# Single gather buffer and one-expert loop steps in the MoE, with the final gain moved, the route tables reordered, and an earlier input load and slab splits

A Trainium2 kernel in raw Bass, reviewed for correctness before it was run.

## The reference

~~~python
import math
import jax, jax.numpy as jnp
from jax import lax
import numpy as np
D_MODEL = 1024
BATCH = 1
SEQ = 1024
DEPTH = 1
HEAD_DIM = 64
N_HEADS = 8
N_KV_HEADS = 2
GQA_GROUP = N_HEADS // N_KV_HEADS
WINDOW = 128
BLOCK = 128
ROT_DIM = HEAD_DIM // 4
ROPE_THETA = 500000.0
ATTN_WIDTH = N_HEADS * HEAD_DIM
KV_WIDTH = N_KV_HEADS * HEAD_DIM
CHUNK = 128
G_GROUPS = 8
G_GROUP_DIM = 64
G_WIDTH = G_GROUPS * G_GROUP_DIM
Q_END = ATTN_WIDTH
K_END = Q_END + KV_WIDTH
V_END = K_END + KV_WIDTH
Z_END = V_END + 2 * G_WIDTH
GA_END = Z_END + D_MODEL
IN_COLS = GA_END + D_MODEL
N_GROUPS = 4
EXPERTS_PER_GROUP = 8
N_EXPERTS = N_GROUPS * EXPERTS_PER_GROUP
TOP_K = 2
D_EXPERT = 512
EPS = 1e-5
NEG_INF = -1e30
kernel_name = "hybrid_swa_sink_chunked_gmlp_hier_moe"
def rms_norm(x, g):
    xf = x.astype(jnp.float32)
    y = xf * lax.rsqrt(jnp.mean(xf * xf, axis=-1, keepdims=True) + EPS)
    return (y * g.astype(jnp.float32)).astype(x.dtype)
def layer_norm(x, g, b):
    xf = x.astype(jnp.float32)
    mu = jnp.mean(xf, axis=-1, keepdims=True)
    var = jnp.mean(jnp.square(xf - mu), axis=-1, keepdims=True)
    y = (xf - mu) * lax.rsqrt(var + EPS)
    return (y * g.astype(jnp.float32) + b.astype(jnp.float32)).astype(x.dtype)
def rope_tables(seq):
    inv_freq = ROPE_THETA ** (-jnp.arange(0, ROT_DIM, 2, dtype=jnp.float32) / ROT_DIM)
    pos = jnp.arange(seq, dtype=jnp.float32)
    ang = pos[:, None] * inv_freq[None, :]
    return jnp.cos(ang), jnp.sin(ang)
def partial_rope(t, cos, sin):
    tr, tp = t[..., :ROT_DIM], t[..., ROT_DIM:]
    t1 = tr[..., :ROT_DIM // 2].astype(jnp.float32)
    t2 = tr[..., ROT_DIM // 2:].astype(jnp.float32)
    c = cos[None, :, None, :]
    s = sin[None, :, None, :]
    rot = jnp.concatenate([t1 * c - t2 * s, t2 * c + t1 * s], axis=-1)
    return jnp.concatenate([rot.astype(t.dtype), tp], axis=-1)
def sliding_window_sink_attention(q, k, v, sinks):
    b, s = q.shape[0], q.shape[1]
    nb = s // BLOCK
    q = q.reshape(b, nb, BLOCK, N_KV_HEADS, GQA_GROUP, HEAD_DIM)
    k = k.reshape(b, nb, BLOCK, N_KV_HEADS, HEAD_DIM)
    v = v.reshape(b, nb, BLOCK, N_KV_HEADS, HEAD_DIM)
    prev = lambda t: jnp.concatenate([jnp.zeros_like(t[:, :1]), t[:, :-1]], axis=1)
    kk = jnp.concatenate([prev(k), k], axis=2)
    vv = jnp.concatenate([prev(v), v], axis=2)
    scores = jnp.einsum("bnqhgd,bnkhd->bnhgqk", q, kk,
                        preferred_element_type=jnp.float32) * (1.0 / math.sqrt(HEAD_DIM))
    qi = jnp.arange(BLOCK)[:, None]
    kj = jnp.arange(2 * BLOCK)[None, :]
    rel = qi + BLOCK - kj
    band = (rel >= 0) & (rel < WINDOW)
    has_prev = (jnp.arange(nb) > 0)[:, None, None] | (kj >= BLOCK)[None]
    valid = band[None] & has_prev
    scores = jnp.where(valid[None, :, None, None], scores, NEG_INF)
    sink = jnp.broadcast_to(
        sinks.astype(jnp.float32).reshape(N_KV_HEADS, GQA_GROUP)[None, None, :, :, None, None],
        scores.shape[:-1] + (1,))
    probs = jax.nn.softmax(jnp.concatenate([scores, sink], axis=-1), axis=-1)[..., :-1]
    out = jnp.einsum("bnhgqk,bnkhd->bnqhgd", probs.astype(vv.dtype), vv)
    return out.reshape(b, s, ATTN_WIDTH)
def chunked_spatial_gating(z, ln_g, ln_b, w_s, b_s):
    b, s = z.shape[0], z.shape[1]
    nc = s // CHUNK
    u, v = z[..., :G_WIDTH], z[..., G_WIDTH:]
    v = layer_norm(v, ln_g, ln_b).reshape(b, nc, CHUNK, G_GROUPS, G_GROUP_DIM)
    causal = jnp.tril(jnp.ones((CHUNK, CHUNK), dtype=w_s.dtype))
    w = w_s * causal[None]
    mixed = jnp.einsum("gqp,bcpgd->bcqgd", w, v) + b_s.T[None, None, :, :, None]
    return u * mixed.reshape(b, s, G_WIDTH)
def hierarchical_moe(h, wg, bg, we, be, w_gate, w_up, w_down):
    b, s, d = h.shape
    t = h.reshape(b * s, d)
    g_logits = (t @ wg).astype(jnp.float32) + bg.astype(jnp.float32)
    g_prob = jax.nn.softmax(g_logits, axis=-1)
    g_sel = jnp.argmax(g_prob, axis=-1)
    g_w = jnp.take_along_axis(g_prob, g_sel[:, None], axis=-1)
    e_logits = ((t @ we).astype(jnp.float32) + be.astype(jnp.float32)).reshape(-1, N_GROUPS, EXPERTS_PER_GROUP)
    e_in_group = jnp.take_along_axis(e_logits, g_sel[:, None, None], axis=1)[:, 0]
    top_logit, top_idx = lax.top_k(e_in_group, TOP_K)
    weights = g_w * jax.nn.softmax(top_logit, axis=-1)
    expert_id = (g_sel[:, None] * EXPERTS_PER_GROUP + top_idx).reshape(-1)
    order = jnp.argsort(expert_id)
    tok = order // TOP_K
    xs = t[tok]
    ws = weights.reshape(-1)[order]
    sizes = jnp.bincount(expert_id, length=N_EXPERTS).astype(jnp.int32)
    hid = jax.nn.silu(lax.ragged_dot(xs, w_gate, sizes)) * lax.ragged_dot(xs, w_up, sizes)
    ys = lax.ragged_dot(hid, w_down, sizes) * ws[:, None].astype(hid.dtype)
    out = jnp.zeros_like(t).at[tok].add(ys.astype(t.dtype))
    return out.reshape(b, s, d)
def setup_inputs(seed: int = 0) -> dict:
    key = jax.random.key(seed)
    ks = jax.random.split(key, 24)
    n = lambda k, shape, scale: jax.random.normal(k, shape, jnp.float32) * scale
    return {
        "x": n(ks[0], (BATCH, SEQ, D_MODEL), 1.0),
        "norm1_g": 1.0 + n(ks[1], (DEPTH, D_MODEL), 0.05),
        "w_in": n(ks[2], (DEPTH, D_MODEL, IN_COLS), D_MODEL ** -0.5),
        "attn_sinks": n(ks[3], (DEPTH, N_HEADS), 1.0),
        "gmlp_ln_g": 1.0 + n(ks[4], (DEPTH, G_WIDTH), 0.05),
        "gmlp_ln_b": n(ks[5], (DEPTH, G_WIDTH), 0.05),
        "gmlp_ws": n(ks[6], (DEPTH, G_GROUPS, CHUNK, CHUNK), CHUNK ** -0.5),
        "gmlp_bs": 1.0 + n(ks[7], (DEPTH, G_GROUPS, CHUNK), 0.1),
        "w_attn_branch": n(ks[8], (DEPTH, ATTN_WIDTH, D_MODEL), ATTN_WIDTH ** -0.5),
        "w_gmlp_branch": n(ks[9], (DEPTH, G_WIDTH, D_MODEL), G_WIDTH ** -0.5),
        "w_out": n(ks[10], (DEPTH, D_MODEL, D_MODEL), D_MODEL ** -0.5),
        "norm2_g": 1.0 + n(ks[11], (DEPTH, D_MODEL), 0.05),
        "router_group_w": n(ks[12], (DEPTH, D_MODEL, N_GROUPS), D_MODEL ** -0.5),
        "router_group_b": n(ks[13], (DEPTH, N_GROUPS), 0.01),
        "router_expert_w": n(ks[14], (DEPTH, D_MODEL, N_EXPERTS), D_MODEL ** -0.5),
        "router_expert_b": n(ks[15], (DEPTH, N_EXPERTS), 0.01),
        "expert_w_gate": n(ks[16], (DEPTH, N_EXPERTS, D_MODEL, D_EXPERT), D_MODEL ** -0.5),
        "expert_w_up": n(ks[17], (DEPTH, N_EXPERTS, D_MODEL, D_EXPERT), D_MODEL ** -0.5),
        "expert_w_down": n(ks[18], (DEPTH, N_EXPERTS, D_EXPERT, D_MODEL), D_EXPERT ** -0.5),
        "final_norm_g": 1.0 + n(ks[19], (D_MODEL,), 0.05),
    }
def reference(x, norm1_g, w_in, attn_sinks, gmlp_ln_g, gmlp_ln_b, gmlp_ws, gmlp_bs,
              w_attn_branch, w_gmlp_branch, w_out, norm2_g, router_group_w, router_group_b,
              router_expert_w, router_expert_b, expert_w_gate, expert_w_up, expert_w_down,
              final_norm_g):
    b, s, _ = x.shape
    cos, sin = rope_tables(s)
    for l in range(DEPTH):
        h = rms_norm(x, norm1_g[l])
        proj = h @ w_in[l]
        q, k, v, z, ga, gg = jnp.split(proj, [Q_END, K_END, V_END, Z_END, GA_END], axis=-1)
        q = partial_rope(q.reshape(b, s, N_HEADS, HEAD_DIM), cos, sin)
        k = partial_rope(k.reshape(b, s, N_KV_HEADS, HEAD_DIM), cos, sin)
        v = v.reshape(b, s, N_KV_HEADS, HEAD_DIM)
        a = sliding_window_sink_attention(q, k, v, attn_sinks[l]) @ w_attn_branch[l]
        g = chunked_spatial_gating(jax.nn.gelu(z), gmlp_ln_g[l], gmlp_ln_b[l],
                                   gmlp_ws[l], gmlp_bs[l]) @ w_gmlp_branch[l]
        mixed = jax.nn.sigmoid(ga) * a + jax.nn.sigmoid(gg) * g
        x = x + mixed @ w_out[l]
        x = x + hierarchical_moe(rms_norm(x, norm2_g[l]), router_group_w[l], router_group_b[l],
                                 router_expert_w[l], router_expert_b[l], expert_w_gate[l],
                                 expert_w_up[l], expert_w_down[l])
    return rms_norm(x, final_norm_g)
_drawn_inputs = setup_inputs
def setup_inputs(seed=0):
    import zlib
    import numpy as np
    out = dict(_drawn_inputs(seed))
    spreads = {}
    factors = {'attn_sinks': 6.922, 'router_group_b': 5.232, 'router_expert_b': 4.779}
    for name, (base, spread) in spreads.items():
        noise = np.random.default_rng([zlib.crc32(name.encode()), seed]).standard_normal(out[name].shape)
        drawn = base * np.exp(spread * noise) if base else spread * noise
        out[name] = __import__('jax').numpy.asarray(drawn.astype(out[name].dtype))
    for name, factor in factors.items():
        out[name] = (out[name] * factor).astype(out[name].dtype)
    return out
~~~

## The kernel before

This version passed the check below.

Parts that the change does not touch are left out, as marked.

~~~python
from contextlib import ExitStack
import numpy as np
import concourse.bass as bass
from concourse import mybir
F32 = mybir.dt.float32
F32R = mybir.dt.float32r
BF16 = mybir.dt.bfloat16
I32 = mybir.dt.int32
ACT = mybir.ActivationFunctionType
ALU = mybir.AluOpType
AX_X = mybir.AxisListType.X
P = 128
SEQ = 1024
D = 1024
KT = D // P
TILES = SEQ // P
HEADS, KV_HEADS, HD = 8, 2, 64
PAIRS = HEADS // KV_HEADS
ROT = HD // 4
QKV = HEADS * HD + 2 * KV_HEADS * HD
GW = 512
GROUPS = 8
# ... lines 23 to 26 left out
IN_COLS = GG0 + D
N_GRP, PER_GRP = 4, 8
NE = N_GRP * PER_GRP
F = 512
EPS = 1e-5
NEG = -1e30
HALF = 512
SLAB = 2048
RAW_SLOTS, SPLIT_SLOTS = 3, 6
MORE_SLOTS = 3
MAX_OVER = 2 * SEQ // P - 1
ITEMS = NE + MAX_OVER
GPAD = 8
LOGITS = GPAD + NE
FAR = 4096
SLAB_A, SLAB_B, SLAB_C0, SLAB_C1, SLAB_E0, SLAB_E1, SLAB_O, SLAB_X = 0, 3, 7, 10, 13, 16, 19, 23
SLAB_WIDE = SLAB_X + 4
SLAB_TAIL = SLAB_X + 6 * NE - 2
SLAB_OVER = SLAB_TAIL + 2
C_ID, C_SLOT, C_TRI, C_COS, C_SIN = 0, 128, 256, 384, 512
C_GROUP, C_IOTA32, C_P, C_TILE, C_J = 640, 672, 704, 705, 713
C_END = C_J + MAX_OVER + 1
M_CAUSAL = 5 * 256
M_END = M_CAUSAL + 128
# ... lines 51 to 79 left out
def wait_apart(eng, sem, count, carrier, more=()):
    for s, c in [(sem, count), *more]:
        wait(eng, s, c)
    if type(count) is not int:
        carrier()
def over_tiles(eng, body, between=(), before_last=None):
    body(0, 0, True, False)
    for work in between[:1]:
# ... lines 88 to 98 left out
def build(nc, x, norm1_g, w_in, attn_sinks, gmlp_ln_g, gmlp_ln_b, gmlp_ws, gmlp_bs, w_attn_branch,
# ... lines 100 to 102 left out
    def scratch(name, cols):
        return nc.dram_tensor(name, (SEQ, cols), F32, kind="Internal").ap()
# ... lines 105 to 130 left out
    with ExitStack() as ctx:
        def sb(name, shape, dt=F32):
            return ctx.enter_context(nc.sbuf_tensor(name, shape, dt))
        def ps(name, shape, dt=F32):
            return ctx.enter_context(nc.psum_tensor(name, shape, dt))
        def sem(name):
            return ctx.enter_context(nc.semaphore(name))
# ... lines 138 to 200 left out
        c_z = [area(arena, 5120, 2 * GW), area(arena, 0, 2 * GW)]
        c_out = area(arena, 1536, 2, HALF)
        c_g = area(arena, 2560, 2, GW)
        o_mix = area(arena, 2560, 2, D)
        late = xgt[:, :, :].rearrange("p k t -> p (k t)")
        o_h2T = area(late, 1024, KT, P)
        o_h2 = area(late, 2048, D)
        o_x = [area(late, 0, D), area(late, 3072, D)]
        o_x2 = area(late, 4096, D)
        e_xs = [area(late, 0, D), area(late, 3072, D)]
        e_y = area(late, 1024, D)
        e_hid = area(late, 2048, F)
        e_sil = area(late, 2560, F)
        gf = wsT[:, :, :].rearrange("p g q -> p (g q)")
        e_hot = area(late, 4096, 512).bitcast(BF16).rearrange("p (i s) -> p i s", i=TILES)
        route = area(late, 5792, ITEMS * TILES * 5 // 2).bitcast(BF16).rearrange("p (m i c) -> p m i c", m=ITEMS, i=TILES)
        pos = area(late, 4608, ITEMS, TILES)
        junk = area(late, 5280, 512).bitcast(BF16)
        passed = area(late, 5280, MAX_OVER + 1, NE)
        chosen = area(late, 6736, TILES * NE // 2).bitcast(BF16).rearrange("p (i e) -> p i e", e=NE)
        csum = area(late, 6864, (TILES + 1) * NE // 2).bitcast(BF16).rearrange("p (i e) -> p i e", e=NE)
        lg = area(late, 7008, 2, LOGITS)
        ev, gmask, hot1 = (area(late, 7088 + NE * n, NE) for n in range(3))
# ... lines 224 to 312 left out
        def raw_slot(base, times):
# ... lines 314 to 320 left out
            return slot, SLAB_WIDE // RAW_SLOTS + (base - SLAB_WIDE - MORE_SLOTS) // wide + 1 + times, wide
        def split_hi(act, base, times=0):
            slot, uses, _ = raw_slot(base, times)
            wait(act, raw_in[slot], uses * 16)
            wait(act, slab_free, base + times * 6 - SPLIT_SLOTS + 1)
            nc.scalar.activation(whi[:, base % SPLIT_SLOTS, :], raw_slots[slot], ACT.Copy).then_inc(hi_conv, 1)
        def split_lo(dve, base, times=0):
            slot, uses, _ = raw_slot(base, times)
            wait(dve, raw_in[slot], uses * 16)
# ... lines 330 to 334 left out
            wait(pe, hi_conv, base + times * 6 + 1)
            wait(pe, lo_conv, base + times * 6 + 1)
        def product(out_ap, hi, lo, base, col, width, k, k_slab, first, last):
            s = base % SPLIT_SLOTS
            at = k_slab * width[0] + col
            wh, wl = whi[:, s, at:at + width[1]], wlo[:, s, at:at + width[1]]
            nc.tensor.matmul(out_ap, hi[:, k, :], wh, start=first, stop=False)
            nc.tensor.matmul(out_ap, hi[:, k, :], wl, start=False, stop=False)
            return nc.tensor.matmul(out_ap, lo[:, k, :], wh, start=False, stop=last)
        block = ctx.enter_context(nc.Block())
        @block.sync
        def _(sp):
            def load(src, base, times=0):
                slot, _, ring = raw_slot(base, times)
                wait(sp, hi_conv, base + times * 6 - ring + 1)
                wait(sp, lo_conv, base + times * 6 - ring + 1)
                dst = raw_slots[slot].rearrange("p (k n) -> p k n", n=src.shape[-1])
                sp.dma_start(dst, src).then_inc(raw_in[slot], 16)
            def expert(w, e, j):
                rows_ = SLAB // w.shape[-1] * P
                return w[0, bass.ds(e, 1), j * rows_:(j + 1) * rows_, :].rearrange("a (k p) n -> p (a k) n", p=P)
            def load_slabs(*numbers):
                for n in numbers:
                    if n < SLAB_X:
                        load(slabs[n], n)
                    else:
                        e, j = (0, n - SLAB_X) if n < SLAB_X + 4 else (1, n - SLAB_X - 4)
                        load(expert((expert_w_gate, expert_w_up)[j // 2], e, j % 2), n)
            def ahead(t):
                return not (type(t) is int and t > TILES - 3)
            sp.dma_start(a_x[:, 0, :], x_rows[0:P, :]).then_inc(x_in[0], 16)
            load_slabs(0, 1)
            sp.dma_start(a_x[:, 1, :], x_rows[P:2 * P, :]).then_inc(x_in[1], 16)
            load_slabs(2)
            sp.dma_start(con[:, P:], consts[:, P:]).then_inc(con_in, 16)
            load_slabs(3, 4, 5)
            def load_qkv(t, u, count):
                wait(sp, qkv_out[u], count)
                sp.dma_start(b_qkv[:, u, :], qkv_d[rows(t), :]).then_inc(qkv_in[u], 16)
            def stage_a(pair, u, first, last):
                t = 2 * pair + u
                if ahead(t):
                    wait(sp, x_turned, t + 1)
                    wait(sp, sq_done, t + 1)
                    sp.dma_start(a_x[:, u, :], x_rows[rows(t + 2), :]).then_inc(x_in[u], 16)
                wait(sp, rope_done, t + 1)
                sp.dma_start(qkv_d[rows(t), :], a_qkv[:, u, :]).then_inc(qkv_out[u], 16)
            def prepare_b():
                load_slabs(6, 7)
                sp.wait_ge(setup_done, 1)
                load_qkv(0, 0, 16)
                load_qkv(1, 1, 16)
            over_tiles(sp, stage_a, before_last=prepare_b)
            load_slabs(8)
            def load_src(c_stage, t, u, pair):
                if c_stage >= 2:
                    wait(sp, g_out[u], 16 * pair + 16)
                else:
                    wait(sp, ao_out[u], 16 * pair + 16)
                sp.dma_start(c_src[u], (g_d if c_stage >= 2 else ao_d)[rows(t), :]).then_inc(src_in[u], 16)
            def load_z(t, u, pair):
                wait(sp, z_out[u], 16 * pair + 16)
                sp.dma_start(c_z[u], z_d[rows(t), :]).then_inc(z_in[u], 16)
            def load_sum(c_stage, t, u, pair):
                wait(sp, gate_out[u], 64 * (c_stage - 2) + 16 * pair + 16)
                col = (c_stage - 2) * HALF
                sp.dma_start(c_z[u][:, 0:HALF], am_d[rows(t), col:col + HALF]).then_inc(am_in[u], 16)
            def stage_b(pair, u, first, last):
                t = 2 * pair + u
                if ahead(t):
# ... lines 405 to 452 left out
            def load_ox(t, u):
                sp.dma_start(o_x[u], x_rows[rows(t), :]).then_inc(ox_in[u], 16)
            load_ox(0, 0)
            for u in range(2):
                sp.wait_ge(gate_out[u], 16 * 16)
            load_ox(1, 1)
            def stage_o(pair, u, first, last):
# ... lines 460 to 470 left out
                wait(sp, h2_done, t + 1)
                sp.dma_start(h2_d[rows(t), :], o_h2).then_inc(h2_out, 16)
            over_tiles(sp, stage_o, before_last=lambda: load_slabs(25, 26, 27))
            def expert_step(e, slabs_of):
# ... lines 475 to 499 left out
        def _(pool):
            def carry(place):
                return lambda: nc.gpsimd.tensor_tensor(scrap[:, place:place + 1], mhalf[:], mhalf[:], ALU.add)
            pool.wait_ge(raw_in[1], 16)
# ... lines 504 to 516 left out
            def stage_a(pair, u, first, last):
                t = 2 * pair + u
                wait_apart(pool, sq_done, t + 1, carry(0))
                inverse_root(meansq[:, u:u + 1], eps_done, t + 1, rstd[:, bass.ds(t, 1)], rstd_done)
            pool.wait_ge(mh_set, 1)
            def set_up():
# ... lines 523 to 528 left out
                causal = m_in[:, M_CAUSAL:M_END].unsqueeze(1).broadcast_to([P, GROUPS, P])
                nc.gpsimd.tensor_tensor(wsT[:], wsT[:], causal, ALU.mult).then_inc(setup_done, 1)
            over_tiles(pool, stage_a, before_last=set_up)
            pool.wait_ge(ws_turned, 1)
            for n, v in enumerate((gmlp_ln_g, gmlp_ln_b)):
                pool.dma_start(chan[:, n, :], v.broadcast_to([P, GW])).then_inc(chan_in, 16)
            def ln_root(pair, u, first, last):
                t = 2 * pair + u
                wait_apart(pool, ln_stat, t + 1, carry(0))
                inverse_root(lnmv[:, u, 1:2], ln_eps, t + 1, lnrs[:, u:u + 1], ln_rstd)
            over_tiles(pool, ln_root)
# ... lines 540 to 545 left out
            def weights(t, u):
                G = nc.gpsimd
                wait_apart(pool, exps_done, t + 1, carry(7))
                pool.drain()
                G.tensor_tensor(wts[:, 0:1], ex[:, u], gsum[:, u], ALU.mult)
# ... lines 551 to 575 left out
            def norm2_root(pair, u, first, last):
                t = 2 * pair + u
                wait_apart(pool, sq2_done, t + 1, carry(0))
                inverse_root(meansq[:, u:u + 1], eps2_done, t + 1, rstd2[:, u:u + 1], rstd2_done)
                if not (type(t) is int and t < 2):
                    weights(t - 2, u)
            over_tiles(pool, norm2_root)
            weights(TILES - 2, 0)
            weights(TILES - 1, 1)
            def one_hot(m, more=()):
                wait_apart(pool, tab_done, m, carry(1), more)
                nc.gpsimd.tensor_copy(e_pos[:], pos[:, bass.ds(m, 1), :].rearrange("p a i -> p (a i)")).then_inc(pos_copied, 1)
                wait_apart(pool, pos_copied, m - 1, carry(2))
                for i in range(TILES):
                    last = nc.gpsimd.tensor_scalar(e_hot[:, i, :], con[:, C_SLOT:C_SLOT + P], e_pos[:, i:i + 1], None, ALU.is_equal)
                last.then_inc(hot_done, 1)
            def gather(m, u, turned):
                wait_apart(pool, tab_read, m + 1, carry(3), [(xs_in, 16 * m)])
                nc.gpsimd.tensor_copy(e_grow[:], e_row[:, bass.ds(m, 1)]).then_inc(row_copied, 1)
                wait_apart(pool, row_copied, m + 1, carry(4), [(xs_turned, turned)])
                nc.gpsimd.indirect_dma_start(
                    out=e_xs[u], out_offset=None, in_=h2_d,
                    in_offset=bass.IndirectOffsetOnAxis(ap=e_grow[:, 0:1], axis=0),
                    bounds_check=SEQ - 1, oob_is_err=False).then_inc(xs_in, 16)
            def scatter(m):
                wait_apart(pool, y_out, 16 * m, carry(5))
                nc.gpsimd.tensor_copy(e_srow[:], e_row[:, bass.ds(m, 1)]).then_inc(srow_copied, 1)
                wait_apart(pool, srow_copied, m + 1, carry(6), [(y_done, m + 1)])
                nc.gpsimd.indirect_dma_start(
                    out=acc_d, out_offset=bass.IndirectOffsetOnAxis(ap=e_srow[:, 0:1], axis=0),
                    in_=e_y, in_offset=None, bounds_check=SEQ - 1, oob_is_err=False,
                    compute_op=ALU.add).then_inc(y_out, 16)
            pool.wait_ge(pos_done, 1)
            pool.wait_ge(h2_out, 16 * TILES)
            pool.wait_ge(acc_out, 16 * TILES)
            gather(0, 0, 0)
            gather(1, 1, 0)
            pool.dma_start(gf, final_norm_g.rearrange("(a n) -> a n", a=1).broadcast_to([P, D])).then_inc(gf_in, 16)
            def step(e, u):
                fixed = type(e) is int
                if not fixed or e + 2 < NE:
                    one_hot(e + 2)
                if not fixed or 2 <= e <= NE + 1:
                    scatter(e - 2)
                if not fixed or e + 2 < NE:
                    gather(e + 2, u, e + 1)
            for e in range(4):
                step(e, e % 2)
            with pool.Fori(2, NE // 2 - 1) as pair:
                for u in range(2):
                    step(2 * pair + u, u)
            for e in range(NE - 2, NE + 2):
                step(e, e % 2)
            pool.wait_ge(over_listed, 1)
            n_over = pool.value_load(over_n[0:1, 0:1], min_val=0, max_val=MAX_OVER)
            with pool.If(n_over > 0):
                with pool.Fori(0, MAX_OVER) as item:
                    with pool.If(n_over > item):
                        one_hot(item + NE, [(over_pos, item + 1)])
                        gather(item + NE, 0, item + NE)
                        scatter(item + NE)
                        pool.drain()
                        wait_apart(pool, y_out, (item + NE + 1) * 16, carry(0))
            pool.drain()
            pool.wait_ge(y_out, 16 * NE)
            nc.gpsimd.tensor_tensor(scrap[:, 0:1], mhalf[:], mhalf[:], ALU.add).then_inc(moe_done, 1)
            for t in range(TILES):
                pool.wait_ge(f_sq, t + 1)
                inverse_root(rstd[:, t:t + 1], f_eps, t + 1, hrstd[:, t:t + 1], f_rstd)
        @block.scalar
        def _(act):
            def carry():
                nc.scalar.activation(scrap_a[:], epsc[:], ACT.Copy)
            act.dma_start(con[:, 0:P], consts[:, 0:P]).then_inc(ident_in, 16)
# ... lines 650 to 654 left out
            def square_a(t, u, pair):
                wait(act, x_in[u], 16 * pair + 16)
                wait(act, rstd_done, t - 1)
                wait(act, sq_done, t)
                nc.scalar.activation(a_junk, a_x[:, u, :], ACT.Square, scale=D ** -0.5,
                                     accum_out=meansq[:, u:u + 1]).then_inc(sq_done, 1)
            square_a(0, 0, 0)
            split_hi(act, 0)
# ... lines 663 to 681 left out
            def copy_ws():
                split_hi(act, 4)
                act.wait_ge(ws_turned, 1)
                nc.scalar.copy(wsT[:, 0:4, :].rearrange("p g q -> p (g q)"), p6[:])
                nc.scalar.copy(wsT[:, 4:8, :].rearrange("p g q -> p (g q)"), p7[:]).then_inc(ws_copied, 1)
            over_tiles(act, stage_a, [lambda: split_hi(act, 3), copy_ws], lambda: split_hi(act, 5))
            def stage_b(pair, u, first, last):
                t = 2 * pair + u
                wait(act, qk_turned, t + 1)
                nc.scalar.copy(b_qT[:, :, :].rearrange("p j t -> p (j t)"), pX[:, 1, :]).then_inc(qT_done, 1)
                def exps(j):
                    n = 4 * t + j
                    wait(act, nmax_done, n + 1)
                    wait(act, p_turned, n - 1)
                    for m in range(KV_HEADS):
                        h = 2 * j + m
                        last_ = nc.scalar.activation(b_p[:, j % 2, 256 * m:256 * m + 256], pA[1][:, j % 2, 256 * m:256 * m + 256],
                                                     ACT.Exp, bias=nmax[:, h:h + 1], scale=HD ** -0.5, accum_out=esum[:, h:h + 1])
                    last_.then_inc(exp_done, 1)
                exps(0)
                if first:
                    split_hi(act, 6)
                exps(1)
                exps(2)
                t_next = 0 if last else t + 1
                stage_half(1, t_next, half_no(1, t + 1, 0), 0)
                exps(3)
                wait(act, sink_arg, t + 1)
                nc.scalar.activation(sinke[:], sinke[:], ACT.Exp).then_inc(sink_exp, 1)
                wait(act, zv_done, t + 1)
                wait(act, z_out[1 - u], 16 * (pair + u))
                if first:
                    act.wait_ge(qkv_out[0], 64)
                    act.wait_ge(qkv_out[1], 64)
                scale = rstd[:, bass.ds(t, 1)]
                nc.scalar.activation(b_z[:, 1, :], pA[0][:, 0, :], ACT.Copy, scale=scale).then_inc(zv_read, 1)
                stage_half(1, t_next, half_no(1, t + 1, 1), 1)
                act.drain()
                wait_apart(act, half_free, half_no(1, t, 1) + 1, carry)
                nc.scalar.activation(b_z[:, 0, :], pA[0][:, 1, :], ACT.Copy, scale=scale).then_inc(act_evac, 1)
            over_tiles(act, stage_b, [lambda: split_hi(act, 7)], lambda: split_hi(act, 8))
            for c_stage in range(4):
                gmlp = c_stage == 0
                base = 8 * c_stage
                half_stage = 2 + c_stage
                def gelu(t, u, pair):
                    wait(act, z_in[u], 16 * pair + 16)
                    nc.scalar.activation(c_z[u], c_z[u], ACT.Gelu_apprx_tanh).then_inc(gelu_done, 1)
                if gmlp:
                    gelu(0, 0, 0)
                def stage_c(pair, u, first, last):
                    t = 2 * pair + u
                    wait(act, src_turned, base + t + 1)
                    nc.scalar.copy(bth[:, :, :].rearrange("p k t -> p (k t)"), pX[:, 0, :]).then_inc(hi_src, 1)
                    if gmlp and first:
                        split_hi(act, 9)
                    if not (last and c_stage == 3):
                        for h in range(2):
                            stage_half(half_stage, 0 if last else t + 1, half_no(half_stage, t + 1, h), h)
# ... lines 741 to 749 left out
            def stage_mix(t, h):
                wait(act, mix_turned, 2 * t + h + 1)
                wait(act, half_free, half_no(6, t, h) - 1)
                nc.scalar.activation(sth[:, 4 * h:4 * h + 4, :].rearrange("p k t -> p (k t)"), pX[:, h, :], ACT.Copy, scale=0.5).then_inc(hi_half, 1)
            stage_mix(0, 0)
            stage_mix(0, 1)
# ... lines 756 to 789 left out
            def stage_xs(m, item=None):
                wait(act, xs_turned, m + 1)
                wait(act, slab_free, before(up_count, m, item))
                nc.scalar.copy(sth[:, 0:4, :].rearrange("p k t -> p (k t)"), pX[:, 0, :])
                nc.scalar.copy(sth[:, 4:8, :].rearrange("p k t -> p (k t)"), pX[:, 1, :]).then_inc(hi_xs, 1)
            def silu(m, item=None):
                wait(act, slab_free, gate_count(m, item))
# ... lines 797 to 807 left out
            stage_xs(0)
            def step(e):
                fixed = type(e) is int
                if not fixed or e >= 2:
# ... lines 812 to 850 left out
        def _(dve):
            V = nc.vector
# ... lines 853 to 858 left out
            def x_to_sbuf(t):
                wait(dve, x_turned, t + 1)
                V.tensor_tensor(xgt[:, :, rows(t)], pX[:, :, :].rearrange("p a (k t) -> p (a k) t", t=P),
                                g1[:].unsqueeze(2).broadcast_to([P, KT, P]), ALU.mult).then_inc(xgt_done, 1)
# ... lines 863 to 875 left out
            def stage_a(pair, u, first, last):
# ... lines 877 to 885 left out
                turn = a_rot[:, 1, :].rearrange("p (h d) -> p h d", d=ROT)
                def table(c0, lo, n):
                    return con[:, bass.ds(t * ROT + c0 + lo, n)].unsqueeze(1).broadcast_to([P, 10, n])
                if first:
# ... lines 890 to 903 left out
            def stage_b(pair, u, first, last):
# ... lines 905 to 918 left out
                                           in1=nsinks[:, 2 * j:2 * j + 2], op0=ALU.mult, op1=ALU.min).then_inc(nmax_done, 1)
                def keep_pT(j):
                    wait(dve, p_turned, 4 * t + j + 1)
                    wait(dve, pv_done, 4 * t + j - 1)
                    if first and j == 1:
                        dve.wait_ge(qkv_out[0], 64)
                    V.tensor_copy(b_pT[:, j % 2, :], (p6, p7)[j % 2][:]).then_inc(pT_done, 1)
                maxima(0)
                maxima(1)
                if first:
                    split_lo(dve, 6)
                keep_pT(0)
                maxima(2)
                keep_pT(1)
                t_next = 0 if last else t + 1
                stage_half(t_next, half_no(1, t + 1, 0), 0)
                maxima(3)
                dve.wait_ge(nmax_done, 4 * t + 4)
                V.tensor_tensor(sinke[:], sinks[:], nmax[:], ALU.add).then_inc(sink_arg, 1)
                keep_pT(2)
# ... lines 939 to 942 left out
                V.reciprocal(rden[:], rden[:])
                keep_pT(3)
                stage_half(t_next, half_no(1, t + 1, 1), 1)
                wait(dve, pv_done, 4 * t + 4)
                wait(dve, ao_out[1 - u], 16 * (pair + u))
                V.tensor_tensor(b_out[:].rearrange("p (m j d) -> p m j d", m=2, d=HD),
                                pX[:, 0, :].rearrange("p (m j d) -> p m j d", m=2, d=HD),
                                rden[:].rearrange("p (j m) -> p m j", m=2).unsqueeze(3).broadcast_to([P, 2, PAIRS, HD]),
                                ALU.mult).then_inc(o_done, 1)
            over_tiles(dve, stage_b, [lambda: split_lo(dve, 7)], lambda: split_lo(dve, 8))
            for c_stage in range(4):
                gmlp, adds = c_stage == 0, c_stage >= 2
                base = 8 * c_stage
                half_stage = 2 + c_stage
                def ln_stats(t, u):
                    wait(dve, gelu_done, t + 1)
                    V.bn_stats(lnst[:], c_z[u][:, GW:2 * GW])
                    dve.drain()
                    V.bn_aggr(lnmv[:, u, :], lnst[:]).then_inc(ln_stat, 1)
# ... lines 962 to 1046 left out
            def stage_o(pair, u, first, last):
# ... lines 1048 to 1050 left out
                    stage_mix(t + 1, 1)
                wait(dve, half_free, half_no(6, t, 1) + 1)
                wait(dve, ox_in[u], 16 * pair + 16)
                wait(dve, acc_out, 16 * t)
                V.tensor_tensor(o_x2, pA[u][:, :, :].rearrange("p a n -> p (a n)"), o_x[u], ALU.add).then_inc(x2_done, 1)
                if not first:
                    keep_logits(t - 1, 1 - u)
                if last:
                    wait(dve, x2_done, t + 1)
                    V.memset(e_xs[0], 0.0)
                    V.memset(e_xs[1], 0.0)
                wait(dve, x2_done, t + 1)
                wait(dve, rstd2_done, t + 1)
                wait(dve, h2_out, 16 * t)
                wait(dve, h2_turned, t)
                V.scalar_tensor_tensor(out=o_h2, in0=o_x2, scalar=rstd2[:, u:u + 1],
                                       in1=chan[:, :, :].rearrange("p a n -> p (a n)"),
                                       op0=ALU.mult, op1=ALU.mult).then_inc(h2_done, 1)
                if not first:
                    choose(t - 1, 1 - u)
            over_tiles(dve, stage_o, [lambda: split_lo(dve, 23), lambda: split_lo(dve, 24)])
            split_lo(dve, 25)
            keep_logits(TILES - 1, 1)
            choose(TILES - 1, 1)
# ... lines 1075 to 1098 left out
            def list_items():
# ... lines 1100 to 1107 left out
                V.tensor_scalar(over_shift[:], over_shift[:], 1.0, float(P), ALU.add, ALU.mult).then_inc(over_listed, 1)
            def tables(m):
                wait(dve, tab_done, m + 1)
                V.tensor_copy(e_tab[:], p7[:, 0:5])
# ... lines 1112 to 1126 left out
            def stage_hid(m, item=None):
                wait(dve, hi_hid, m + 1)
                V.tensor_sub(btl[:, :, :].rearrange("p k t -> p (k t)"), p6[:],
                             bth[:, :, :].rearrange("p k t -> p (k t)").bitcast(F32)).then_inc(lo_hid, 1)
            tables(0)
            first_hots(1)
            tables(1)
            split_lo(dve, 26)
            split_lo(dve, 27)
            stage_xs(0)
            split_lo(dve, 28)
            def step(e):
                fixed = type(e) is int
                if not fixed or 1 <= e < NE - 1:
                    split_lo(dve, *expert_slab(e + 1, 0))
                    split_lo(dve, *expert_slab(e + 1, 1))
                if fixed and e == NE - 1:
                    split_lo(dve, *expert_slab(NE, 4))
                    split_lo(dve, *expert_slab(NE, 5))
                if not fixed or 1 <= e <= NE:
                    stage_hid(e - 1)
                if not fixed or 1 <= e < NE - 2:
                    tables(e + 2)
                if not fixed or e < NE - 1:
                    split_lo(dve, *expert_slab(e + 1, 2))
                    split_lo(dve, *expert_slab(e + 1, 3))
                if not fixed or e < NE:
                    hidden(e)
                if not fixed or e < NE - 1:
                    stage_xs(e + 1)
                if fixed and e == 0:
                    tables(2)
                if not fixed or e < NE - 1:
                    split_lo(dve, *expert_slab(e + 1, 4))
                    split_lo(dve, *expert_slab(e + 1, 5))
            for e, work in enumerate((count_tiles, sum_tiles, list_items)):
                step(e)
                work()
            with dve.Fori(3, NE - 2) as e:
                step(e)
            for e in range(NE - 2, NE + 1):
                step(e)
            dve.wait_ge(over_listed, 1)
            n_over = dve.value_load(over_n[0:1, 0:1], min_val=0, max_val=MAX_OVER)
            picked = area(late, 0, TILES * 5 * NE // 2).bitcast(BF16).rearrange("p (i e) -> p i e", e=NE)
            ppicked = area(late, 640, TILES, NE)
            with dve.If(n_over > 0):
                with dve.Fori(0, MAX_OVER) as item:
                    with dve.If(n_over > item):
                        then(V.tensor_scalar(o_sel[:], con[:, C_IOTA32:C_IOTA32 + NE], over_e[:, bass.ds(item, 1)], None, ALU.is_equal))
# ... lines 1177 to 1200 left out
        def _(pe):
            T = nc.tensor
            def turn_x(t, u, pair):
                wait(pe, x_in[u], 16 * pair + 16)
                wait(pe, xgt_done, t)
                for k in range(KT):
                    last_ = T.transpose(pX[:, k // 4, (k % 4) * P:(k % 4) * P + P], a_x[:, u, k * P:(k + 1) * P], ident)
                last_.then_inc(x_turned, 1)
            def half_ready(n):
                wait(pe, hi_half, n + 1)
# ... lines 1211 to 1237 left out
            over_tiles(pe, stage_a, [turn_ws])
            def stage_b(pair, u, first, last):
                t = 2 * pair + u
                if first:
# ... lines 1242 to 1287 left out
                def turn_qk():
# ... lines 1289 to 1293 left out
                    wait(pe, o_done, t)
                    T.transpose(pX[:, 0, 0:P], b_qkv[:, u, 512:640], ident).then_inc(qk_turned, 1)
                z_part(0)
                turn_qk()
# ... lines 1298 to 1415 left out
            pe.wait_ge(pos_done, 1)
            pe.wait_ge(w_done, TILES + 2)
            def table(m):
                wait(pe, hot_done, m + 1)
                wait(pe, tab_read, m)
                for i in range(TILES):
                    rhs = route[:, bass.ds(m, 1), i, :].rearrange("p a c -> p (a c)")
                    last_ = T.matmul(p7[:, 0:5], e_hot[:, i, :], rhs, start=(i == 0), stop=(i == TILES - 1))
                last_.then_inc(tab_done, 1)
            def turn_xs(m, u):
                wait(pe, xs_in, m * 16 + 16)
                wait(pe, lo_xs, m)
                for k in range(KT):
                    last_ = T.transpose(pX[:, k // 4, (k % 4) * P:(k % 4) * P + P], e_xs[u][:, k * P:(k + 1) * P], ident)
                last_.then_inc(xs_turned, 1)
            def gate_or_up(m, c, slab_of):
                for h in range(2):
                    base, times = slab_of(2 * c + h)
                    slab_ready(pe, base, times)
                    for k in range(4 * h, 4 * h + 4):
                        last_ = product(pA[0][:, c, :], sth, stl, base, 0, (HALF, HALF), k, k % 4, k == 0, k == KT - 1)
                    last_.then_inc(slab_free, 1)
            def turn_hid(m):
                wait(pe, hid_done, m + 1)
                wait(pe, lo_hid, m)
                for k in range(4):
                    last_ = T.transpose(p6[:, k * P:(k + 1) * P], e_hid[:, k * P:(k + 1) * P], ident)
                last_.then_inc(hid_turned, 1)
            def down(m, slab_of):
# ... lines 1445 to 1447 left out
                for h in range(2):
                    base, times = slab_of(4 + h)
                    slab_ready(pe, base, times)
                    for k in range(2 * h, 2 * h + 2):
                        for c in range(2):
                            last_ = product(pA[1][:, c, :], bth, btl, base, c * HALF, (D, HALF), k, k % 2, k == 0, k == 3)
                    last_.then_inc(slab_free, 1)
            table(0)
            table(1)
            turn_xs(0, 0)
            def step(e, u):
                fixed = type(e) is int
                def slab_of(j):
                    return expert_slab(e, j)
                if not fixed or e < NE:
                    wait(pe, hi_xs, e + 1)
                    wait(pe, lo_xs, e + 1)
                    wait(pe, sil_done, e)
                    gate_or_up(e, 0, slab_of)
                if not fixed or 1 <= e <= NE:
                    turn_hid(e - 1)
                if not fixed or e + 2 < NE:
                    table(e + 2)
                if not fixed or e < NE:
                    gate_or_up(e, 1, slab_of)
                if not fixed or e < NE - 1:
                    turn_xs(e + 1, 1 - u)
                if not fixed or 1 <= e <= NE:
                    down(e - 1, slab_of)
            for e in range(4):
                step(e, e % 2)
            with pe.Fori(2, NE // 2 - 1) as pair:
                for u in range(2):
                    step(2 * pair + u, u)
            for e in range(NE - 2, NE + 1):
                step(e, e % 2)
            pe.wait_ge(over_listed, 1)
            n_over = pe.value_load(over_n[0:1, 0:1], min_val=0, max_val=MAX_OVER)
            with pe.If(n_over > 0):
                with pe.Fori(0, MAX_OVER) as item:
                    with pe.If(n_over > item):
                        m = item + NE
                        def slab_of(j):
                            return over_slab(item, j)
                        table(m)
                        turn_xs(m, 0)
                        wait(pe, hi_xs, m + 1)
                        wait(pe, lo_xs, m + 1)
                        gate_or_up(m, 0, slab_of)
                        gate_or_up(m, 1, slab_of)
                        turn_hid(m)
                        down(m, slab_of)
            pe.nop()
_INS = ["x", "norm1_g", "w_in", "attn_sinks", "gmlp_ln_g", "gmlp_ln_b", "gmlp_ws", "gmlp_bs", "w_attn_branch",
        "w_gmlp_branch", "w_out", "norm2_g", "router_group_w", "router_group_b", "router_expert_w",
        "router_expert_b", "expert_w_gate", "expert_w_up", "expert_w_down", "final_norm_g"]
def kernel(**inputs):
    import concourse.bacc as _bacc
    from concourse.bass_utils import run_bass_kernel_spmd as _run
    nc = _bacc.Bacc("TRN2", target_bir_lowering=False, num_devices=1)
    arrays, args = {}, []
    turned = {"norm1_g": lambda a: a.reshape(KT, P).T, "gmlp_bs": lambda a: a[0].T,
              "attn_sinks": lambda a: a.reshape(KV_HEADS, PAIRS).T.reshape(1, HEADS)}
    given = [(name, np.ascontiguousarray(turned.get(name, lambda a: a)(np.asarray(inputs[name])))) for name in _INS]
    given += list(zip(("consts", "masks"), constants()))
    for name, a in given:
        arrays[f"in_{name}_dram"] = a
        args.append(nc.dram_tensor(f"in_{name}_dram", a.shape, mybir.dt.from_np(a.dtype), kind="ExternalInput").ap())
    args.append(nc.dram_tensor("out_0_dram", (1, SEQ, D), F32, kind="ExternalOutput").ap())
# ... lines 1517 to 1520 left out
~~~

## The change

The MoE gathers into one token buffer instead of two. The Pool and PE loops can then step one expert at a time, and the freed columns of `late` hold the final norm gain. The route table matmul and its read move behind the transposes of the next expert's tokens, so that the gate, up and transpose chain comes first. In the dense part, the third input tile is requested before slabs 4 and 5. The conversions of slabs 7 and 8 go inside attention tiles, between the first score steps, instead of between tiles.

~~~diff
--- before.py
+++ after.py
@@ -206,13 +206,13 @@
         o_h2T = area(late, 1024, KT, P)
         o_h2 = area(late, 2048, D)
         o_x = [area(late, 0, D), area(late, 3072, D)]
         o_x2 = area(late, 4096, D)
-        e_xs = [area(late, 0, D), area(late, 3072, D)]
+        e_xs = area(late, 0, D)
         e_y = area(late, 1024, D)
         e_hid = area(late, 2048, F)
         e_sil = area(late, 2560, F)
-        gf = wsT[:, :, :].rearrange("p g q -> p (g q)")
+        gf = area(late, 3072, D)
         e_hot = area(late, 4096, 512).bitcast(BF16).rearrange("p (i s) -> p i s", i=TILES)
         route = area(late, 5792, ITEMS * TILES * 5 // 2).bitcast(BF16).rearrange("p (m i c) -> p m i c", m=ITEMS, i=TILES)
         pos = area(late, 4608, ITEMS, TILES)
         junk = area(late, 5280, 512).bitcast(BF16)
@@ -340,8 +340,10 @@
             wh, wl = whi[:, s, at:at + width[1]], wlo[:, s, at:at + width[1]]
             nc.tensor.matmul(out_ap, hi[:, k, :], wh, start=first, stop=False)
             nc.tensor.matmul(out_ap, hi[:, k, :], wl, start=False, stop=False)
             return nc.tensor.matmul(out_ap, lo[:, k, :], wh, start=False, stop=last)
+        def slabs_of_b(pair, u):
+            return {(0, 0): [6], (0, 1): [7], (TILES // 2 - 1, 0): [8]}.get((pair, u), []) if type(pair) is int else []
         block = ctx.enter_context(nc.Block())
         @block.sync
         def _(sp):
             def load(src, base, times=0):
@@ -366,15 +368,19 @@
             load_slabs(0, 1)
             sp.dma_start(a_x[:, 1, :], x_rows[P:2 * P, :]).then_inc(x_in[1], 16)
             load_slabs(2)
             sp.dma_start(con[:, P:], consts[:, P:]).then_inc(con_in, 16)
-            load_slabs(3, 4, 5)
+            load_slabs(3)
+            sp.wait_ge(x_turned, 1)
+            sp.wait_ge(sq_done, 1)
+            sp.dma_start(a_x[:, 0, :], x_rows[2 * P:3 * P, :]).then_inc(x_in[0], 16)
+            load_slabs(4, 5)
             def load_qkv(t, u, count):
                 wait(sp, qkv_out[u], count)
                 sp.dma_start(b_qkv[:, u, :], qkv_d[rows(t), :]).then_inc(qkv_in[u], 16)
             def stage_a(pair, u, first, last):
                 t = 2 * pair + u
-                if ahead(t):
+                if ahead(t) and not first:
                     wait(sp, x_turned, t + 1)
                     wait(sp, sq_done, t + 1)
                     sp.dma_start(a_x[:, u, :], x_rows[rows(t + 2), :]).then_inc(x_in[u], 16)
                 wait(sp, rope_done, t + 1)
@@ -588,14 +594,14 @@
                 wait_apart(pool, pos_copied, m - 1, carry(2))
                 for i in range(TILES):
                     last = nc.gpsimd.tensor_scalar(e_hot[:, i, :], con[:, C_SLOT:C_SLOT + P], e_pos[:, i:i + 1], None, ALU.is_equal)
                 last.then_inc(hot_done, 1)
-            def gather(m, u, turned):
+            def gather(m):
                 wait_apart(pool, tab_read, m + 1, carry(3), [(xs_in, 16 * m)])
                 nc.gpsimd.tensor_copy(e_grow[:], e_row[:, bass.ds(m, 1)]).then_inc(row_copied, 1)
-                wait_apart(pool, row_copied, m + 1, carry(4), [(xs_turned, turned)])
+                wait_apart(pool, row_copied, m + 1, carry(4), [(xs_turned, m)])
                 nc.gpsimd.indirect_dma_start(
-                    out=e_xs[u], out_offset=None, in_=h2_d,
+                    out=e_xs, out_offset=None, in_=h2_d,
                     in_offset=bass.IndirectOffsetOnAxis(ap=e_grow[:, 0:1], axis=0),
                     bounds_check=SEQ - 1, oob_is_err=False).then_inc(xs_in, 16)
             def scatter(m):
                 wait_apart(pool, y_out, 16 * m, carry(5))
@@ -607,33 +613,32 @@
                     compute_op=ALU.add).then_inc(y_out, 16)
             pool.wait_ge(pos_done, 1)
             pool.wait_ge(h2_out, 16 * TILES)
             pool.wait_ge(acc_out, 16 * TILES)
-            gather(0, 0, 0)
-            gather(1, 1, 0)
+            gather(0)
+            gather(1)
             pool.dma_start(gf, final_norm_g.rearrange("(a n) -> a n", a=1).broadcast_to([P, D])).then_inc(gf_in, 16)
-            def step(e, u):
+            def step(e):
                 fixed = type(e) is int
                 if not fixed or e + 2 < NE:
                     one_hot(e + 2)
                 if not fixed or 2 <= e <= NE + 1:
                     scatter(e - 2)
                 if not fixed or e + 2 < NE:
-                    gather(e + 2, u, e + 1)
-            for e in range(4):
-                step(e, e % 2)
-            with pool.Fori(2, NE // 2 - 1) as pair:
-                for u in range(2):
-                    step(2 * pair + u, u)
+                    gather(e + 2)
+            for e in range(3):
+                step(e)
+            with pool.Fori(3, NE - 2) as e:
+                step(e)
             for e in range(NE - 2, NE + 2):
-                step(e, e % 2)
+                step(e)
             pool.wait_ge(over_listed, 1)
             n_over = pool.value_load(over_n[0:1, 0:1], min_val=0, max_val=MAX_OVER)
             with pool.If(n_over > 0):
                 with pool.Fori(0, MAX_OVER) as item:
                     with pool.If(n_over > item):
                         one_hot(item + NE, [(over_pos, item + 1)])
-                        gather(item + NE, 0, item + NE)
+                        gather(item + NE)
                         scatter(item + NE)
                         pool.drain()
                         wait_apart(pool, y_out, (item + NE + 1) * 16, carry(0))
             pool.drain()
@@ -698,10 +703,10 @@
                         last_ = nc.scalar.activation(b_p[:, j % 2, 256 * m:256 * m + 256], pA[1][:, j % 2, 256 * m:256 * m + 256],
                                                      ACT.Exp, bias=nmax[:, h:h + 1], scale=HD ** -0.5, accum_out=esum[:, h:h + 1])
                     last_.then_inc(exp_done, 1)
                 exps(0)
-                if first:
-                    split_hi(act, 6)
+                for n in slabs_of_b(pair, u):
+                    split_hi(act, n)
                 exps(1)
                 exps(2)
                 t_next = 0 if last else t + 1
                 stage_half(1, t_next, half_no(1, t + 1, 0), 0)
@@ -718,9 +723,9 @@
                 stage_half(1, t_next, half_no(1, t + 1, 1), 1)
                 act.drain()
                 wait_apart(act, half_free, half_no(1, t, 1) + 1, carry)
                 nc.scalar.activation(b_z[:, 0, :], pA[0][:, 1, :], ACT.Copy, scale=scale).then_inc(act_evac, 1)
-            over_tiles(act, stage_b, [lambda: split_hi(act, 7)], lambda: split_hi(act, 8))
+            over_tiles(act, stage_b)
             for c_stage in range(4):
                 gmlp = c_stage == 0
                 base = 8 * c_stage
                 half_stage = 2 + c_stage
@@ -924,10 +929,10 @@
                         dve.wait_ge(qkv_out[0], 64)
                     V.tensor_copy(b_pT[:, j % 2, :], (p6, p7)[j % 2][:]).then_inc(pT_done, 1)
                 maxima(0)
                 maxima(1)
-                if first:
-                    split_lo(dve, 6)
+                for n in slabs_of_b(pair, u):
+                    split_lo(dve, n)
                 keep_pT(0)
                 maxima(2)
                 keep_pT(1)
                 t_next = 0 if last else t + 1
@@ -948,9 +953,9 @@
                 V.tensor_tensor(b_out[:].rearrange("p (m j d) -> p m j d", m=2, d=HD),
                                 pX[:, 0, :].rearrange("p (m j d) -> p m j d", m=2, d=HD),
                                 rden[:].rearrange("p (j m) -> p m j", m=2).unsqueeze(3).broadcast_to([P, 2, PAIRS, HD]),
                                 ALU.mult).then_inc(o_done, 1)
-            over_tiles(dve, stage_b, [lambda: split_lo(dve, 7)], lambda: split_lo(dve, 8))
+            over_tiles(dve, stage_b)
             for c_stage in range(4):
                 gmlp, adds = c_stage == 0, c_stage >= 2
                 base = 8 * c_stage
                 half_stage = 2 + c_stage
@@ -1056,10 +1061,9 @@
                 if not first:
                     keep_logits(t - 1, 1 - u)
                 if last:
                     wait(dve, x2_done, t + 1)
-                    V.memset(e_xs[0], 0.0)
-                    V.memset(e_xs[1], 0.0)
+                    V.memset(e_xs, 0.0)
                 wait(dve, x2_done, t + 1)
                 wait(dve, rstd2_done, t + 1)
                 wait(dve, h2_out, 16 * t)
                 wait(dve, h2_turned, t)
@@ -1144,19 +1148,17 @@
                     split_lo(dve, *expert_slab(NE, 4))
                     split_lo(dve, *expert_slab(NE, 5))
                 if not fixed or 1 <= e <= NE:
                     stage_hid(e - 1)
-                if not fixed or 1 <= e < NE - 2:
-                    tables(e + 2)
                 if not fixed or e < NE - 1:
                     split_lo(dve, *expert_slab(e + 1, 2))
                     split_lo(dve, *expert_slab(e + 1, 3))
                 if not fixed or e < NE:
                     hidden(e)
                 if not fixed or e < NE - 1:
                     stage_xs(e + 1)
-                if fixed and e == 0:
-                    tables(2)
+                if not fixed or e + 2 < NE:
+                    tables(e + 2)
                 if not fixed or e < NE - 1:
                     split_lo(dve, *expert_slab(e + 1, 4))
                     split_lo(dve, *expert_slab(e + 1, 5))
             for e, work in enumerate((count_tiles, sum_tiles, list_items)):
@@ -1421,13 +1423,13 @@
                 for i in range(TILES):
                     rhs = route[:, bass.ds(m, 1), i, :].rearrange("p a c -> p (a c)")
                     last_ = T.matmul(p7[:, 0:5], e_hot[:, i, :], rhs, start=(i == 0), stop=(i == TILES - 1))
                 last_.then_inc(tab_done, 1)
-            def turn_xs(m, u):
+            def turn_xs(m):
                 wait(pe, xs_in, m * 16 + 16)
                 wait(pe, lo_xs, m)
                 for k in range(KT):
-                    last_ = T.transpose(pX[:, k // 4, (k % 4) * P:(k % 4) * P + P], e_xs[u][:, k * P:(k + 1) * P], ident)
+                    last_ = T.transpose(pX[:, k // 4, (k % 4) * P:(k % 4) * P + P], e_xs[:, k * P:(k + 1) * P], ident)
                 last_.then_inc(xs_turned, 1)
             def gate_or_up(m, c, slab_of):
                 for h in range(2):
                     base, times = slab_of(2 * c + h)
@@ -1453,10 +1455,10 @@
                             last_ = product(pA[1][:, c, :], bth, btl, base, c * HALF, (D, HALF), k, k % 2, k == 0, k == 3)
                     last_.then_inc(slab_free, 1)
             table(0)
             table(1)
-            turn_xs(0, 0)
-            def step(e, u):
+            turn_xs(0)
+            def step(e):
                 fixed = type(e) is int
                 def slab_of(j):
                     return expert_slab(e, j)
                 if not fixed or e < NE:
@@ -1465,23 +1467,22 @@
                     wait(pe, sil_done, e)
                     gate_or_up(e, 0, slab_of)
                 if not fixed or 1 <= e <= NE:
                     turn_hid(e - 1)
-                if not fixed or e + 2 < NE:
-                    table(e + 2)
                 if not fixed or e < NE:
                     gate_or_up(e, 1, slab_of)
                 if not fixed or e < NE - 1:
-                    turn_xs(e + 1, 1 - u)
+                    turn_xs(e + 1)
+                if not fixed or e + 2 < NE:
+                    table(e + 2)
                 if not fixed or 1 <= e <= NE:
                     down(e - 1, slab_of)
-            for e in range(4):
-                step(e, e % 2)
-            with pe.Fori(2, NE // 2 - 1) as pair:
-                for u in range(2):
-                    step(2 * pair + u, u)
+            for e in range(3):
+                step(e)
+            with pe.Fori(3, NE - 2) as e:
+                step(e)
             for e in range(NE - 2, NE + 1):
-                step(e, e % 2)
+                step(e)
             pe.wait_ge(over_listed, 1)
             n_over = pe.value_load(over_n[0:1, 0:1], min_val=0, max_val=MAX_OVER)
             with pe.If(n_over > 0):
                 with pe.Fori(0, MAX_OVER) as item:
@@ -1489,9 +1490,9 @@
                         m = item + NE
                         def slab_of(j):
                             return over_slab(item, j)
                         table(m)
-                        turn_xs(m, 0)
+                        turn_xs(m)
                         wait(pe, hi_xs, m + 1)
                         wait(pe, lo_xs, m + 1)
                         gate_or_up(m, 0, slab_of)
                         gate_or_up(m, 1, slab_of)
~~~

## The check

The check is the build for the chip, then a run in the instruction-level simulator with its race detector on. The run must end, and the outputs must be finite and agree with the reference within bounds. The ways it can end:

A. it passes
B. a data race: two accesses to the same memory (SBUF, PSUM or DRAM) that nothing orders, a PSUM bank conflict among them
C. a semaphore race: a wait that different increments can meet, or an increment or clear that is not ordered with a wait and can change what the wait sees
D. deadlock or hang: instructions wait on each other for ever, whether the build finds the cycle, the simulator stops, or the run times out
E. NaN or inf turns up in an output or on the way
F. wrong values: finite, but they differ from the reference by more than the check allows
G. a read of memory that was never written or still holds another tile's data, or an access out of bounds
H. the build refuses the kernel: no space, an operand or instruction that the hardware rules do not allow, or a check of the builder such as low-precision accumulation
I. the chip stops the program with an error

## The review, before the run

**Single `e_xs` (late 0..1024).** The writer is `gather(m)` and the reader is `turn_xs(m)`.
- Write after read: the gather waits `[(xs_turned, m)]`, so all transposes of m-1 are done.
- Read after write: PE waits `xs_in, m * 16 + 16`. The gather also waits `xs_in, 16 * m`, so only one gather is on that semaphore. The Trainium skill's DMA page says only the full count of 16 means the data has landed, and full counts are what is used.
- For experts 0 to 31, rows skipped by `oob_is_err=False` hold the previous expert's data or the `V.memset(e_xs, 0.0)`. Both are finite, and the scatter drops those rows.
- The memset precedes `h2_done` 8 on DVE, and Pool waits `h2_out, 16 * TILES`.

**Overflow scratch.** `picked` and `ppicked` (late 0..896) now overlay the buffer that held expert 31; before, it was expert 30. DVE has already run `stage_xs(31)` in step 30. That is behind `hi_xs`, and Act raises `hi_xs` only after `xs_turned` 32, so it is ordered.

**Cycles in the MoE.** PE step e now runs gate(e), turn_hid(e-1), up(e), turn_xs(e+1), table(e+2), down(e-1).
- `turn_xs(e+1)` needs gather(e+1) from Pool step e-1. That gather needs DVE `tables(e+1)`, in DVE step e-1, and turn_xs(e), in PE step e-1.
- `table(e+2)` needs `one_hot(e+2)`, the first work of Pool step e, which waits `tab_done` e+2 from PE step e-1.
- DVE `tables(e+2)` follows `stage_xs(e+1)`, just as PE places table after turn_xs. DVE then splits (e+1,4), which needs the slab freed by down(e-1). PE reaches down after table, so no loop closes.
- At the start, gather(1) waits `xs_turned` 1. PE reaches `turn_xs(0)` after table(1), which needs only DVE's tables(0) and first hot rows. No cycle.

**Trip counts.**
- Pool: steps 0..2, 3..29 and 30..33 give one_hot and gather 2..31 and scatter 0..31.
- PE: table 2..31, turn_xs 1..31, gate and up 0..31, down 0..31.
- DVE: tables(e+2) for e = 0..29 gives 2..31, each once and in order.
- Slab slots repeat every six, and one expert uses six, so step-one looping keeps the slot static. DVE already loops this way.

**Banks.** `p7` is rewritten only after `wait(pe, tab_read, m)`, and `pX` only after `lo_xs`. Moving the table changes neither rule.

**Input prefetch.** Tile 2 overwrites `a_x[:, 0, :]` after `x_turned` 1 and `sq_done` 1, the same two conditions as before. Neither needs slab 4 or 5: `square_a(0, 0, 0)` precedes `split_hi(act, 0)`. `and not first` removes exactly the old copy. `first` means t = 0 only, because `if not first: keep_logits(t - 1, 1 - u)` must run for t = 1. `x_in[0]` keeps its count of 32 for pair 1.

**Slab splits 6, 7, 8.** They match (0,0), (0,1) and (3,0), which must be Python integers. `ahead` relies on t = 6 and 7 being int, and `weights(t - 2, u)` relies on t = 0 and 1 being int. Order stays 6, 7, 8 on both Act and DVE. The slots need `slab_free` 1, 2 and 3, all given by the end of stage A. Raw loads 6 and 7 are issued in `prepare_b`, and 8 after stage A.

**`gf` at late 3072..4096.** The earlier owner is `o_x[1]`. Its last read is the x2 add of t = 7, which precedes `h2_done` 8 and then `h2_out` 128, which Pool waits for. The neighbours `e_sil` (to 3072) and `e_hot` (from 4096) only touch its edges.

The place that deserves the least trust is the final norm's data buffers, which are in lines left out. If those tiles lie in `late` across 3072..4096, their loads would overwrite `gf`. Nothing visible puts them there, and the arena and raw slots are free by then.

Numerics are untouched.

Chances: A 77, B 11, C 1, D 4, E 1, F 3, G 1, H 2, I 0.

Forecast: A

## The result

The version passed the check.

## Which parts matter

Each of these was run through the same check:

- the change without its part at lines 370 to 614 (from `load_slabs(3, 4, 5)`) of the kernel before: was refused by the build ("AssertionError: indirect_dma_start: the index AP has 128 indices, but the out AP has 1024 partitions, and the two must be equal. The chip ignores the index AP's length: it uses one index per partition of the out AP, from partition 0 of the index tile onward. On trn2, extra indices went unused and missing ones came from the index tile's next partitions. Slice both APs to the same number of partitions. /   line 1514, in kernel: build(nc, *args) /   line 501, in build: @block.gpsimd")
- the change without its part at lines 928 to 1061 (from `if first:`) of the kernel before: was refused by the build ("AssertionError: ap=AP(tensor=SBTensorHandle(name='xgt', shape=VecI64([128, 8, 1024]), dtype=dt.float32, base_partition=0, manual_sbuf_range=None, manual_base_name=None, donated_from=None), offset=0, ap=[[1, 1024]], const_val=None, runtime_checks=(), dep_tracking_offset=None) /   line 855, in build: @block.vector /   line 1076, in _: over_tiles(dve, stage_o, [lambda: split_lo(dve, 23), lambda: split_lo(dve, 24)])")

## Why

The passing run ended with the race detector on and with values in bounds.

**One gather buffer.** `gather(m)` writes `e_xs` and `turn_xs(m)` reads it.
- The writer is held by `wait_apart(pool, row_copied, m + 1, carry(4), [(xs_turned, m)])`. `xs_turned` reaches m only when the transposes of expert m-1 are done.
- The reader is held by `wait(pe, xs_in, m * 16 + 16)`. The gather also waits `(xs_in, 16 * m)`, so only one gather at a time counts on `xs_in`.
- With two buffers the wait was one lower: `gather(e + 2, u, e + 1)` for m = e + 2, and 0 for expert 1. Keeping the 0 would have let `gather(1)` write rows that PE was still transposing for expert 0, a data race (not run). From expert 2 on, the new order holds the gather as well: PE runs `turn_xs(m - 1)` before `table(m)`, and the gather waits `tab_read, m + 1` (the line that raises it is left out).

**Order of the table work.** In step e, PE runs `turn_xs(e + 1)`, then `table(e + 2)`, then `down(e - 1, slab_of)`.
- DVE runs `stage_xs(e + 1)`, then `tables(e + 2)`, then the split of `expert_slab(e + 1, 4)`. From step 1 on, the split's slot is freed by that `down`, which on PE comes after `table`. DVE waits for the table before it waits for the down, so the two orders agree.
- `table(e + 2)` needs `one_hot(e + 2)`, the first work of Pool step e. The gather just before it, `gather(e + 1)`, waits for `turn_xs(e)`, which PE runs before its step e.

**Trips.** On Pool and PE, steps 0 to 2, a loop over 3 to 29, then a fixed tail give `one_hot`, gather and table 2 to 31. DVE's `if not fixed or e + 2 < NE:` gives tables 2 to 31, once each.

**Moved gain.** `gf` takes late 3072 to 4096, which held `o_x[1]` and the second gather buffer. The last `o_x[1]` read precedes the last `h2_done`, and Pool waits `h2_out, 16 * TILES` before the load. Had any gather still used that second buffer, it could have overwritten the gain (not run).

**Early input.** Tile 2 is requested under the same two conditions as before. `if ahead(t) and not first:` drops the old copy. Without that guard `x_in[0]` would run 16 ahead and a later wait on it could pass early (not run).

**Slab splits.** Act and DVE both use `slabs_of_b`, so 6, 7 and 8 stay in order on both. If (3, 0) did not arrive as Python integers, slab 8 would be skipped and the conversion counts would fall one short (not run).

**Runs with a part left out.** Both were refused by the build before any ordering could be tested.
- With the old lines 370 to 614, `e_xs[u]` indexes what is now one area and picks a row of it: "the index AP has 128 indices, but the out AP has 1024 partitions, and the two must be equal."
- With the old lines 928 to 1061, the refused operand is `ap=[[1, 1024]]` in `stage_o`, which fits the old `V.memset(e_xs[0], 0.0)`.

They show that the buffer's declaration and its uses must change together. They settle nothing about the waits, the new order or the early load. Nothing shown says whether the drawn inputs made `n_over` positive, so the pass may or may not cover the overflow loop. The final norm's buffers are in lines left out; the pass is the evidence that `gf` survives until it is read.

## On a chip

The pass says nothing of time on a chip, so whether the later table work and the earlier input load save any is open; nothing shown measures it. The gather is issued from Pool and its completion is awaited at the full 16, which the Trainium skill's page on DMA gives as the only count meaning that the data has landed. No chip run is shown.

## The review in hindsight

The forecast was right. The step that decided it was checking the write-after-read wait of the single buffer with numbers: "the gather waits `[(xs_turned, m)]`, so all transposes of m-1 are done." Next came reading the new DVE and PE orders side by side and counting tables 2 to 31 on PE and DVE.

One step said more than the printed code supports. "That is behind `hi_xs`" is stated as fact for DVE's `stage_xs`, but only Act's version is printed; DVE's body lies in lines left out. Likewise "the arena and raw slots are free by then" rests on no quoted line. Both fit the pass.

The place named as deserving the least trust, the final norm's buffers against the new `gf`, was a fair choice, since the printed code could not close it.

## What to carry to other kernels

When two buffers become one, raise the writer's wait by one use: the gather of item m must wait until item m-1 has been read, where with two buffers m-2 was enough. Change the declaration and every indexed use together, because an index that chose a buffer now chooses a row of one; here the build refused both halves left behind. When work moves within a step, write the new order of each engine side by side and check that no wait points at something later in a chain that leads back. When a transfer is issued earlier, confirm that the old copy is dropped exactly once, so that the semaphore counts stay the same.
